# A change to a kernel

A Trainium2 kernel in raw Bass. Each change is traced through the code before it is run; then its result is given, and at the end why.

## The inputs

From the reference program:

~~~python
D_MODEL = 1024
BATCH = 1
SEQ = 1024
DEPTH = 2
N_TOKEN_MIXERS = 2
N_MLSTM_LAYERS = (DEPTH + N_TOKEN_MIXERS - 1) // N_TOKEN_MIXERS
N_POOL_LAYERS = DEPTH // N_TOKEN_MIXERS
EXPAND = 2
E_A = EXPAND * D_MODEL
N_HEADS_A = 8
DV_A = E_A // N_HEADS_A
DK_A = DV_A // 2
CONV_K = 4
CHUNK = 128
A_IN_COLS = 3 * E_A + 2 * N_HEADS_A
E_B = EXPAND * D_MODEL
POOL_WINDOWS = (2, 4, 8, 16)
N_GROUPS_B = len(POOL_WINDOWS)
CG_B = E_B // N_GROUPS_B
B_IN_COLS = 2 * E_B
LN_EPS = 1e-5
DEEPNORM_ALPHA = (2.0 * DEPTH) ** 0.25
DEEPNORM_BETA = (8.0 * DEPTH) ** -0.25
kernel_name = "hybrid_mlstm_multiscale_pool_deepnorm"
_drawn_inputs = setup_inputs
def setup_inputs(seed: int = 0) -> dict:
    key = jax.random.key(seed)
    ks = jax.random.split(key, 20)
    NA, NB, H = N_MLSTM_LAYERS, N_POOL_LAYERS, N_HEADS_A
    nrm = lambda k, shape, s: jax.random.normal(k, shape, jnp.float32) * s
    f_bias = jnp.broadcast_to(jnp.linspace(3.0, 6.0, H, dtype=jnp.float32), (NA, H))
    return {
        "x": nrm(ks[0], (BATCH, SEQ, D_MODEL), 1.0),
        "mlstm_w_in": nrm(ks[1], (NA, D_MODEL, A_IN_COLS), D_MODEL ** -0.5),
        "mlstm_conv_w": nrm(ks[2], (NA, CONV_K, E_A), CONV_K ** -0.5),
        "mlstm_conv_b": nrm(ks[3], (NA, E_A), 0.01),
        "mlstm_w_q": nrm(ks[4], (NA, H, DV_A, DK_A), DV_A ** -0.5),
        "mlstm_w_k": nrm(ks[5], (NA, H, DV_A, DK_A), DV_A ** -0.5),
        "mlstm_w_v": nrm(ks[6], (NA, H, DV_A, DV_A), DV_A ** -0.5),
        "mlstm_b_i": nrm(ks[7], (NA, H), 0.1),
        "mlstm_b_f": f_bias + nrm(ks[8], (NA, H), 0.1),
        "mlstm_norm_g": 1.0 + nrm(ks[9], (NA, E_A), 0.02),
        "mlstm_skip": 1.0 + nrm(ks[10], (NA, E_A), 0.02),
        "mlstm_w_out": nrm(ks[11], (NA, E_A, D_MODEL), (E_A ** -0.5) * DEEPNORM_BETA),
        "pool_w_in": nrm(ks[12], (NB, D_MODEL, B_IN_COLS), D_MODEL ** -0.5),
        "pool_w_group": nrm(ks[13], (NB, N_GROUPS_B, CG_B, CG_B), CG_B ** -0.5),
        "pool_scale": 1.0 + nrm(ks[14], (NB, E_B), 0.02),
        "pool_w_out": nrm(ks[15], (NB, E_B, D_MODEL), (E_B ** -0.5) * DEEPNORM_BETA),
        "post_ln_g": 1.0 + nrm(ks[16], (DEPTH, D_MODEL), 0.02),
        "post_ln_b": nrm(ks[17], (DEPTH, D_MODEL), 0.02),
    }
def setup_inputs(seed=0):
    import zlib
    import numpy as np
    out = dict(_drawn_inputs(seed))
    spreads = {}
    factors = {'mlstm_conv_b': 8.0,
     'mlstm_b_i': 64.0,
     'mlstm_norm_g': 31.357,
     'mlstm_skip': 29.076,
     'pool_scale': 27.288}
    for name, (base, spread) in spreads.items():
        noise = np.random.default_rng([zlib.crc32(name.encode()), seed]).standard_normal(out[name].shape)
        drawn = base * np.exp(spread * noise) if base else spread * noise
        out[name] = __import__('jax').numpy.asarray(drawn.astype(out[name].dtype))
    for name, factor in factors.items():
        out[name] = (out[name] * factor).astype(out[name].dtype)
    return out
~~~

## The kernel

This version passes the check below. Parts that the changes do not touch are left out, as marked.

~~~python
from contextlib import ExitStack
import numpy as np
import concourse.bass as bass
import concourse.mybir as mybir
from concourse.alu_op_type import AluOpType as ALU
ACT = mybir.ActivationFunctionType
F32 = mybir.dt.float32
F32R = mybir.dt.float32r
P = 128
S = 1024
D = 1024
E = 2048
HEADS = 8
# ... lines 14 to 18 left out
KT = D // P
ET = E // P
HALF = 512
SLOT = 1024
WINDOWS = (2, 4, 8, 16)
GROUPS = len(WINDOWS)
# ... lines 25 to 58 left out
UNITS = KT * GROUPS
WU_RING = 3
STAGES = 4
# ... lines 62 to 90 left out
def mix_loads(r):
    return [mix_place(n) for n in range(MIX_TICKS)].count(r)
# ... lines 93 to 110 left out
PAIRS = 4 * GROUPS
RING = 6
PRODUCTS = [(0, 1), (0, 2), (0, 7), (0, 6), (1, 1), (0, 5), (1, 2), (0, 3), (0, 4), (1, 6), (1, 7), (1, 5),
            *((p - back, q) for p in range(2, PAIRS)
              for back, q in ((0, 1), (1, 3), (0, 2), (1, 4), (0, 6), (0, 7), (0, 5))),
            (PAIRS - 1, 3), (PAIRS - 1, 4)]
AT = {pq: i for i, pq in enumerate(PRODUCTS)}
TICKS = len(PRODUCTS)
HI_TICK = [i - {6: 4, 7: 5, 5: 5}.get(q, RING) for i, (p, q) in enumerate(PRODUCTS)]
LO_TICK = [i - {6: 4, 7: 4, 5: 5}.get(q, RING) for i, (p, q) in enumerate(PRODUCTS)]
# ... lines 121 to 148 left out
    return sum(1 for _, s in OUT_LIST[:n + 1] if s < STEPS - 1)
COL_W, COL_B, COL_G, COL_SKIP = 0, 4 * ET, 5 * ET, 6 * ET
COL_SCALE, COL_LNG, COL_LNB = 7 * ET, 8 * ET, 8 * ET + KT
# ... lines 152 to 158 stand in the diff
FIX_SETS = GROUPS + sum(win - 1 for win in WINDOWS)
LATE = NC - 1
def a_loads(p):
# ... lines 162 to 164 left out
def formed(n):
    return by_vector(n), [by_vector(i) for i in range(n + 1)].count(by_vector(n))
# ... lines 167 to 169 left out
def build(nc, x, x_t, p_in, p_gates, p_cols, b_i, b_f, p_qkv, w_out, p_z, p_wu, p_wg, p_out, ln_g, ln_b, out):
# ... lines 171 to 174 left out
    folded = nc.dram_tensor("folded", (P, PAIRS // 2, 2, 2, 4, P), F32, kind="Internal").ap()
# ... lines 176 to 179 left out
    with ExitStack() as ctx:
# ... lines 181 to 279 left out
        with ExitStack() as own:
# ... lines 281 to 291 left out
            gate_b = sB("gate_b", [P, 2, HALF])
# ... lines 293 to 304 left out
        wide = pb("wide", [P, 4, HALF])
# ... lines 306 to 390 left out
        z_tanh = sem("z_tanh")
        z_gated = sem("z_gated")
# ... lines 393 to 420 left out
        v_low = sem("v_low")
        v_rounded = sem("v_rounded")
# ... lines 423 to 464 left out
        prod = sem("prod")
        snap, SNAP = s_high, NC * HEADS
        c11 = sem("c11")
# ... lines 468 to 475 stand in the diff
        wy_done = sem("wy_done")
        y7_in = sem("y7_in")
        w_summed = sem("w_summed")
# ... lines 479 to 489 left out
        fold_out = [sem(f"fold_out{c}") for c in range(STAGES)]
# ... lines 491 to 507 left out
        def link(eng, ins, s, value):
            ins.then_inc(s, 1)
            eng.wait_ge(s, value)
# ... lines 511 to 522 left out
        def block_raw(i):
            p, q = PRODUCTS[i]
# ... lines 525 to 540 left out
        def is_u(p):
            return p % 2 == 1
        def target(p, j, n):
            if is_u(p):
                return u_buf[:, j, PAD + n * HALF:PAD + (n + 1) * HALF]
            return zz[:, (p // 2) % 2, j, half(n)]
# ... lines 547 to 580 left out
        def _(sp):
# ... lines 582 to 664 left out
            def load_a(p, j):
                if p % 2:
                    for c in range(STAGES):
                        sp.wait_ge(fold_out[c], 32 * (p // 4 + 1))
                if p >= 2:
                    sp.wait_ge(blk_lo, AT[p - 2, 4 if j else 3] + 1)
                src = folded[:, p // 2, j, :, :, :] if p % 2 else p_z[p // 2, :, j, :, :, :]
                sp.dma_start(a_raw[:, p % 2, 2 * j:2 * j + 2, :],
                             src.rearrange("c h t f -> c h (t f)")).then_inc(a_in[p % 2][j], 16)
# ... lines 674 to 699 left out
            def store_fold(s):
                g, c = s // KT, s % KT
                sp.wait_ge(fold_taken, s + 1)
                sp.dma_start(folded[:, 2 * g:2 * g + 2, :, c // 4, c % 4, :].rearrange("c q j f -> c (q j) f"),
                             stage_of(s)[:, s % STAGES, :].rearrange("p (q f) -> p q f", q=4)
                             ).then_inc(fold_out[s % STAGES], 16)
# ... lines 706 to 781 left out
            def load_wy(n):
                q, s = OUT_LIST[n]
                raw, _, _ = wy_slot(n)
                if n < OUT_RING:
                    sp.wait_ge(prod, AT[PAIRS - 1, SLOT_FREE[n]] + 1)
# ... lines 787 to 838 left out
        def _(pool):
# ... lines 840 to 866 left out
            def sum_step(n, w, sums, done):
# ... lines 868 to 870 left out
                dst, src, adds = ((five, a21, False), (five, a22, True), (seven, a11, False), (seven, a21, True),
# ... lines 872 to 874 left out
                if adds:
                    pool.dma_start(dst, src, accum_op=ALU.add).then_inc(done, 16)
                else:
                    pool.dma_start(dst, src).then_inc(done, 16)
# ... lines 879 to 912 left out
            for c in range(STAGES):
                pool.wait_ge(fold_out[c], 16 * (UNITS // STAGES))
# ... lines 915 to 926 left out
        def _(act):
# ... lines 928 to 931 left out
            def operand_hi(n):
                b, part = x_piece(n)
                dst, src = ((xa[:, B11], xa_raw[:, T2_LO]), (xb[:, T1_HI], xa_raw[:, T1_LO]),
                            (xa[:, B21], xa_raw[:, T4_LO]), (xb[:, B22_HI], xa_raw[:, B22_LO]),
                            (xb[:, T3], xb_raw[:, T3 + 1]), (xb[:, T4_HI], xa_raw[:, T4_LO]),
                            (xb[:, T2_HI], xa_raw[:, T2_LO]), (xb[:, T1_HI], xa_raw[:, T1_LO]))[b]
                m = n % 2
                if b == 0:
                    act.wait_ge(x_tile_in[n], 16)
                elif b < 4:
                    act.wait_ge(x_late_in if (b, m) == (1, 1) else (xt_in[2], xt_in[1], xt_in[3])[b - 1], 16)
                else:
                    act.wait_ge(ax_sum, {4: 1 + m, 5: 7 + m, 6: 4 + 2 * m, 7: 3 + 2 * m}[b])
                if b >= 6:
                    act.wait_ge(in_prod, AT_A[1, QUARTER + 2] + 1)
                act.activation(dst[:, part, :], src[:, part, :], ACT.Copy).then_inc(ax_hi, 1)
# ... lines 948 to 974 left out
            def in_snapshot(p, q):
# ... lines 976 to 983 left out
                act.activation(in_target(p, j, n), wide[:, p % 2, :], ACT.Copy).then_inc(in_snap, 1)
            def in_copy(p, j, n):
                act.wait_ge(in_prod, AT_A[p, QUARTER + 2 * j + 1] + 1)
                act.activation(in_target(p, j, n), wide[:, 2 * j + n, :], ACT.Copy).then_inc(((in_c11, in_c12), (in_c21, in_c22))[j][n], 1)
            def in_upper_right(p):
# ... lines 989 to 991 left out
                if kind == O_OF:
                    act.wait_ge(z_gated, 4 * h + 4)
# ... lines 994 to 997 left out
            def tanh_z(h, n):
                ready, value, (j, m) = ((in_c11, 3 * h + 2, (0, 0)), (in_c22, 3 * h + 2, (1, 1)), (in_c21, 3 * h + 2, (1, 0)),
                                        (in_c12, 3 * h + 2, (0, 1)))[n]
                act.wait_ge(ready, value)
                if n >= 2:
                    act.wait_ge(z_gated, 4 * h + n - 1)
                elif n and h:
                    act.wait_ge(*h_stored(h - 1, 5))
                elif h:
                    act.wait_ge(z_gated, 4 * h - 1)
                dst = o_buf[:, 0, half(1)] if n % 2 else z_gate[:, :]
                act.activation(dst, z_buf[:, j, half(m)], ACT.Tanh, scale=0.5).then_inc(z_tanh, 1)
            def tanh_o(h, n):
                ready, (j, m) = ((in_c11, (0, 0)), (in_c22, (1, 1)), (in_c21, (1, 0)))[n]
                act.wait_ge(ready, 3 * h + 3)
                act.activation(o_buf[:, j, half(m)], o_buf[:, j, half(m)], ACT.Tanh, scale=0.5).then_inc(o_tanh, 1)
            def first_tap(h, j):
                if h == 0:
                    act.wait_ge(cols_in, 16)
                    act.wait_ge(vec_step, VEC_START)
                act.wait_ge(in_c21 if j else in_c11, 3 * h + 1)
                act.wait_ge(in_c22 if j else in_c12, 3 * h + 1)
                act.activation(xc_at(h, j), xm_at(h, j), ACT.Identity,
                               scale=cols[:, COL_W + 3 * ET + 2 * h + j:COL_W + 3 * ET + 2 * h + j + 1],
                               bias=cols[:, COL_B + 2 * h + j:COL_B + 2 * h + j + 1]).then_inc(conv_first, 1)
            def tanh_conv(h, j):
# ... lines 1024 to 1028 left out
                act.activation(conv_t[:, j, :], xc_at(h, j), ACT.Tanh).then_inc(conv_tanh, 1)
# ... lines 1030 to 1032 left out
            def skip_term(h, j):
# ... lines 1034 to 1038 left out
                act.activation(f_buf[:, j, :], xc_at(h, j), ACT.Identity, scale=cols[:, at:at + 1]).then_inc(skip_made, 1)
# ... lines 1040 to 1053 left out
            def round_v(h, n):
                if n == 0:
                    act.wait_ge(k_full, 2 * h + 2)
                else:
                    act.wait_ge(v_low, 3 * h + 3)
# ... lines 1059 to 1061 left out
                act.activation((to, hi)[n], raw, ACT.Copy).then_inc(v_rounded, 1)
            def take_q(h, n):
                act.wait_ge(q_full, 2 * h + n + 1)
                b = wide[:, ((h + 1) % 2, 2)[n], :]
                act.activation(qT[:, half(n)], b, ACT.Copy, scale=DK ** -0.5).then_inc(q_taken, 1)
# ... lines 1067 to 1071 left out
            def decay(h, c):
# ... lines 1073 to 1077 left out
                act.activation(wgt[:, :], m_bc[:, tile(c)], ACT.Exp, scale=-1.0, bias=gcol_at(c, 0, h)).then_inc(wgt_ready, 1)
            def weighted_k(h, c):
                act.wait_ge(s_full, NC * h + c + 1)
                act.activation(kw[:, :], ps_inter[:, 0:P], ACT.Identity, scale=gcol_at(c, 3, h))
                act.activation(kw_hi[:, :], ps_inter[:, 0:P], ACT.Identity, scale=gcol_at(c, 3, h)).then_inc(kw_made, 1)
# ... lines 1083 to 1094 left out
            def gate_rows(m):
                act.wait_ge(gate_in, 64)
                act.wait_ge(gates_full, 4)
                at = gate_group(2 + m)
                gate(act.activation(gate_rest[gate_group(m), 0:HALF], ps_state[at, :], ACT.Identity, bias=bias[at, :]))
# ... lines 1100 to 1110 left out
            def abs_log_gates():
                act.wait_ge(gate_in, 96)
                act.wait_ge(const_set, CONST_SETS)
                gate(act.activation(f_abs, f_row, ACT.Abs))
                gate(act.activation(f_abs, f_abs, ACT.Exp, scale=-1.0))
                gate(act.activation(f_abs, f_abs, ACT.Ln, bias=1.0))
                assert n[0] == ACT_LN
                act.preload_act_table(ACT.Tanh)
            def gate_weights():
                act.wait_ge(gate_vec, VEC_ROWS)
                gate(act.activation(inter, m_row, ACT.Exp, scale=-1.0, bias=m_prev))
                assert n[0] == ACT_EI
            def last_weights():
                gate(act.activation(floor, m_full, ACT.Exp, scale=-1.0))
                gate(act.activation(source, rest, ACT.Exp, bias=m_last))
                assert n[0] == ACT_ROWS
# ... lines 1127 to 1226 left out
            def first_layer_out():
# ... lines 1228 to 1245 left out
                tanh_z(last, 2)
                decay(last, 1)
                tanh_z(last, 3)
# ... lines 1249 to 1302 left out
            operand_hi(0)
            in_high(0)
            operand_hi(1)
            in_high(1)
            operand_hi(2)
            operand_hi(3)
            operand_hi(4)
            operand_hi(5)
            in_high(2)
            in_high(3)
            operand_hi(6)
            operand_hi(7)
            operand_hi(8)
            operand_hi(9)
            operand_hi(10)
# ... lines 1318 to 1323 stand in the diff
            in_copy(0, 1, 0)
            in_copy(0, 0, 1)
            first_tap(0, 1)
            first_tap(0, 0)
# ... lines 1328 to 1349 stand in the diff
            in_high(12)
            tanh_conv(0, 1)
            tanh_z(0, 1)
# ... lines 1353 to 1364 left out
            in_copy(1, 0, 1)
# ... lines 1366 to 1391 left out
            def norm_tile(t):
                act.wait_ge(ln_rstd, rstd_count(t) + 1)
                act.activation(acc[:, t, :], acc[:, t, :], ACT.Identity, scale=rstd[:, t:t + 1],
                               bias=small[:, 1, t:t + 1]).then_inc(ln_x, 1)
            def form_x(n):
                f = n % KT
                act.wait_ge(x1_full, n + 1)
                act.activation(x_form(n), x_bank(n), ACT.Identity,
                               scale=cols[:, COL_LNG + f:COL_LNG + f + 1],
                               bias=cols[:, COL_LNB + f:COL_LNB + f + 1]).then_inc(x1_taken[0], 1)
            def first_half_hi(n):
                by, count = formed(n)
                act.wait_ge(x1_taken[by], count)
                act.activation(xa[:, (B11, B21)[n // 4], n % 4, :], x_form(n), ACT.Copy).then_inc(x0_hi, 1)
            def combined_hi(n):
                q, m = X_SPLIT[n]
                dst, src, ready = {7: (xb[:, T3], xb_raw[:, T3 + 1], (0, m)), 6: (xb[:, T2_HI], xa_raw[:, T2_LO], (2, m)),
# ... lines 1409 to 1411 left out
                act.wait_ge(x_added, X_COMBINE.index(ready) + 1)
                act.activation(dst[:, :, part], src[:, :, part], ACT.Copy).then_inc(x_hi_done, 1)
            def unit_take(s):
                act.wait_ge(fold_full, s + 1)
                if s >= STAGES:
                    act.wait_ge(fold_out[s % STAGES], 16 * (s // STAGES))
                dst = stage if s >= KT else stage_first
                act.activation(dst[:, s % STAGES, :], spare_banks[spare_bank(("F", s))], ACT.Copy).then_inc(fold_taken, 1)
# ... lines 1420 to 1423 left out
            def block_hi(i):
                p, q = PRODUCTS[i]
# ... lines 1426 to 1434 left out
            def prepare(i):
                if i < len(STAGE):
                    kind, n = STAGE[i]
                    if kind == "K":
                        mw_high(n)
                    elif kind == "F" and n >= FIRST_UNITS:
                        if n % KT == 0:
# ... lines 1442 to 1447 stand in the diff
                    for t in range(4):
                        sum_squares(t, 0, squares_a[:, :])
                if kind == "F":
# ... lines 1451 to 1516 left out
                unit_take(31)
            mix_tail()
            def snapshot(t, p, q):
# ... lines 1520 to 1533 stand in the diff
                        act.wait_ge(pooled, POOLED + (p - 2 if q == 1 else p - 1))
                elif p >= 4:
                    act.wait_ge(y_made, Y_MADE + Y_PARTS * (p // 2 - 1))
                    act.wait_ge(*y_stored(p // 2 - 2, 1))
            def tick(t):
                p, q = PRODUCTS[t]
# ... lines 1540 to 1542 left out
                    snapshot(t, p, q)
                elif q == 3:
                    act.wait_ge(prod, t + 1)
# ... lines 1546 to 1561 stand in the diff
                raw, hi, _ = wy_slot(n)
                act.wait_ge(*slot_loads(n))
                act.activation(hi, raw, ACT.Copy).then_inc(wy_hi, 1)
            for t in range(TICKS):
# ... lines 1566 to 1568 left out
                if TICKS - 8 <= t < TICKS - 4:
                    wy_high(t - (TICKS - 8))
                elif t == TICKS - 3:
# ... lines 1572 to 1577 stand in the diff
                    sum_squares(n - OUT_AT[5] - 1, NC, squares_b)
            for t in range(4, LATE - 1):
                sum_squares(t, NC, squares_b)
        @block.vector
        def _(dve):
# ... lines 1583 to 1592 left out
            def operand_lo(n):
                b, part = x_piece(n)
                lo, raw, hi = ((xa[:, B11 + 1], xa_raw[:, T2_LO], xa[:, B11]),
                               (xb[:, T2_HI], xa_raw[:, T1_LO], xb[:, T1_HI]),
                               (xa[:, B21 + 1], xa_raw[:, T4_LO], xa[:, B21]),
                               (xa[:, B22_LO], xa_raw[:, B22_LO], xb[:, B22_HI]),
                               (xb[:, T3 + 1], xb_raw[:, T3 + 1], xb[:, T3]),
                               (xa[:, T4_LO], xa_raw[:, T4_LO], xb[:, T4_HI]),
                               (xa[:, T2_LO], xa_raw[:, T2_LO], xb[:, T2_HI]),
                               (xa[:, T1_LO], xa_raw[:, T1_LO], xb[:, T1_HI]))[b]
                dve.wait_ge(ax_hi, n + 1)
                dve.tensor_tensor(lo[:, part, :], raw[:, part, :], hi[:, part, :].bitcast(F32), ALU.subtract).then_inc(ax_lo, 1)
# ... lines 1605 to 1624 left out
            def in_low(i):
                if i >= TICKS_A:
                    return
                dve.wait_ge(in_hi, i + 1)
                p, q = PRODUCTS_A[i]
                if q == 6:
                    dve.wait_ge(in_add, 4 * (p - PLAIN) + 3)
                dve.tensor_tensor(inb[:, i % RING_A, 1, :], in_source(i), inb[:, i % RING_A, 0, :].bitcast(F32),
                                  ALU.subtract).then_inc(in_lo, 1)
# ... lines 1634 to 1657 left out
            def in_join(p, q):
# ... lines 1659 to 1663 left out
                dve.tensor_tensor(dst, wide[:, at, :], dst, op).then_inc(done, 1)
            def gate_out_z(h, n):
# ... lines 1666 to 1668 left out
                dve.scalar_tensor_tensor(out=z_buf[:, j, half(m)], in0=t, scalar=1.0, in1=z_buf[:, j, half(m)],
                                         op0=ALU.add, op1=ALU.mult).then_inc(z_gated, 1)
            def tap(h, j, i):
                w = HALO - i
                at = COL_W + w * ET + 2 * h + j
                if i == 1:
                    dve.wait_ge(conv_first, 2 * h + 2 - j)
                ins = dve.scalar_tensor_tensor(out=xc_at(h, j), in0=xm_at(h, j, i), scalar=cols[:, at:at + 1],
                                               in1=xc_at(h, j), op0=ALU.mult, op1=ALU.add)
                if i < HALO:
                    step(ins)
                else:
                    ins.then_inc(conv_ready, 1)
            def gate_conv(h, j):
                dve.wait_ge(conv_tanh, 2 * h + 2 - j)
                dve.scalar_tensor_tensor(out=xc_at(h, j), in0=conv_t[:, j, :], scalar=1.0, in1=xc_at(h, j),
                                         op0=ALU.add, op1=ALU.mult).then_inc(xc_ready, 1)
# ... lines 1686 to 1694 left out
            def low_qkv(h):
                dve.wait_ge(qkv_high, h + 1)
                dve.tensor_tensor(qkv[:, 1, :], qkv_raw[:, 1, :], qkv[:, 0, :].bitcast(F32), ALU.subtract
                                  ).then_inc(qkv_low, 1)
            def gcol_at(c, q, h):
                return gcol[:, q, h, c:c + 1]
            def weighted_q(h):
                dve.wait_ge(decay_in, 32 * (h + 1))
                dve.wait_ge(q_taken, 2 * (h + 1))
                dve.tensor_tensor(qw[:, :], qw[:, :], qT[:, :], ALU.mult).then_inc(qw_ready, 1)
            def weighted_s(h, c):
                dve.wait_ge(s_full, NC * h + c + 1)
                dve.wait_ge(wgt_ready, NC * h + c + 1)
                dve.tensor_tensor(sT[:, :], ps_s[:, 0:P], wgt[:, :], ALU.mult).then_inc(s_taken, 1)
            def low_v(h, n):
# ... lines 1710 to 1713 left out
                else:
                    dve.wait_ge(v_rounded, 2 * h + 1)
                    raw = v_at(h, 1)[:, :, 0:DV].rearrange("p (a b) d -> p a b d", b=2)
                    hi = lo = qkv[:, :, 0:2 * DV].rearrange("p a (b d) -> p a b d", b=2)
                dve.tensor_tensor(lo, raw, hi.bitcast(F32), ALU.subtract).then_inc(v_low, 1)
# ... lines 1719 to 1724 left out
            def scales(h, f):
# ... lines 1726 to 1728 left out
                step(dve.scalar_tensor_tensor(out=big, in0=num[:, part, DV], scalar=-1.0,
                                              in1=gcol[:, 2, h, part], op0=ALU.mult, op1=ALU.max), wait=False)
# ... lines 1731 to 1734 left out
                step(dve.tensor_tensor(r2, r, r, ALU.mult))
                step(dve.tensor_tensor(var, r2, mv[:, part, 1], ALU.mult))
                dve.tensor_scalar(var, var, EPS, None, ALU.add).then_inc(var_ready, 1)
            def norm_scale(h, f):
                part = slice(4 * f, 4 * f + 4)
                dve.wait_ge(rstd_ready, 2 * h + f + 1)
                step(dve.tensor_tensor(small[:, 2, part], small[:, 1, part], rstd[:, part], ALU.mult))
                dve.scalar_tensor_tensor(out=small[:, 0, part], in0=mv[:, part, 0], scalar=-1.0,
                                         in1=small[:, 2, part], op0=ALU.mult, op1=ALU.mult).then_inc(norm_ready, 1)
            def next_state(h, c):
# ... lines 1745 to 1747 left out
                else:
                    if (h, c) == (0, 1):
                        dve.wait_ge(wc_in, 16)
                    dve.scalar_tensor_tensor(out=state[:, :], in0=state[:, :], scalar=wc_bc[:, h * NC + c:h * NC + c + 1],
                                             in1=ps_state[:, 0:DV + 1], op0=ALU.mult, op1=ALU.add
# ... lines 1753 to 1756 left out
            def y_factor_o(h, m):
                part = (slice(None), m % 2, half(m // 2))
                ready, value = ((o_tanh, 3 * h + 1), (o_tanh, 3 * h + 3), (in_c12, 3 * h + 3), (o_tanh, 3 * h + 2))[m]
                dve.wait_ge(ready, value)
                dve.wait_ge(z_gated, 4 * h + (1, 3, 4, 2)[m])
                dve.scalar_tensor_tensor(out=o_buf[part], in0=o_buf[part], scalar=1.0, in1=z_buf[part],
                                         op0=ALU.add, op1=ALU.mult).then_inc(y_ready, 1)
            def y_factor_f(h, m):
                part = (slice(None), m % 2, half(m // 2))
                dve.wait_ge(skip_made, 2 * h + 2)
                dve.tensor_tensor(f_buf[part], f_buf[part], z_buf[part], ALU.mult).then_inc(y_ready, 1)
            def y_turned(h, m, b=None):
                j, n = m % 2, m // 2
                part = (slice(None), j, half(n))
                at = COL_G + 2 * h + j
# ... lines 1772 to 1774 left out
                dve.scalar_tensor_tensor(out=o_buf[part], in0=turned, scalar=cols[:, at:at + 1], in1=o_buf[part],
                                         op0=ALU.mult, op1=ALU.mult).then_inc(turn_taken, 1)
# ... lines 1777 to 1788 left out
            def gate_sum(m):
                dve.wait_ge(gate_act, m + 1)
                at = gate_group(m)
                gate(dve.tensor_tensor(kT[at, 0:HALF], ps_state[at, :], gate_rest[at, 0:HALF], ALU.add))
# ... lines 1793 to 1800 stand in the diff
                return row.rearrange("p (h c) -> p h c", c=NC)
            def log_gates():
                dve.wait_ge(const_set, CONST_SETS)
                dve.wait_ge(gate_act, ACT_LN)
                gate(dve.scalar_tensor_tensor(out=lf_row, in0=f_row, scalar=0.0, in1=f_abs,
                                              op0=ALU.min, op1=ALU.subtract))
                gate(dve.tensor_tensor_scan(bcum, ones, lf_row, 0.0, ALU.mult, ALU.add))
            def running_max():
                gate(dve.tensor_tensor(rest, i_row, bcum, ALU.subtract))
                gate(dve.tensor_tensor_scan(m_own, zeros, rest, -FAR, ALU.add, ALU.max))
                gate(dve.transpose(sum_end, bcum[:, CHUNK - 32:CHUNK]))
                gate(dve.transpose(max_end, m_own[:, CHUNK - 32:CHUNK]))
                gate(dve.tensor_copy(step_sum[:, :, 1:NC + 1], by_end(sum_end)))
                gate(dve.tensor_tensor(step_max[:, :, 1:NC + 1], by_end(sum_end), by_end(max_end), ALU.add))
                gate(dve.tensor_tensor_scan(start_flat, step_flat, max_flat, 0.0, ALU.add, ALU.max))
                gate(dve.tensor_copy(by_end(start_rows), m_start[:, :, 0:NC]))
                gate(dve.transpose(m_col, start_rows))
                gate(dve.tensor_scalar(m_row, m_own, m_prev, None, ALU.max))
                assert gates[0] == VEC_M
                gate(dve.tensor_tensor(m_full, bcum, m_row, ALU.add))
                gate(dve.tensor_scalar(m_last, m_row[:, CHUNK - 1:CHUNK], -1.0, None, ALU.mult))
                assert gates[0] == VEC_ROWS
# ... lines 1823 to 2060 left out
            operand_lo(0)
            in_low(0)
            operand_lo(1)
            in_low(1)
            operand_lo(2)
            operand_lo(3)
            operand_lo(4)
            operand_lo(5)
            in_low(2)
            in_low(3)
            operand_lo(6)
            operand_lo(7)
            operand_sum(0)
            operand_sum(1)
# ... lines 2075 to 2117 stand in the diff
            gate_conv(0, 1)
            gate_conv(0, 0)
            low_xm(0, 0)
# ... lines 2121 to 2152 left out
            def mix_in(q, i):
# ... lines 2154 to 2157 left out
                if q in (2, 7, 4):
                    dve.wait_ge(x_in[t // 4], 64)
                    ins = dve.scalar_tensor_tensor(out=part, in0=part, scalar=ALPHA, in1=mix_banks[i], op0=ALU.mult, op1=ALU.add)
                elif q == 3:
                    ins = dve.scalar_tensor_tensor(out=part, in0=part, scalar=ALPHA, in1=mix_banks[i], op0=ALU.mult, op1=ALU.add,
                                                   accum_out=small[:, n, t:t + 1])
                else:
                    ins = dve.scalar_tensor_tensor(out=part, in0=mix_banks[i], scalar=1.0 if q == 1 else -1.0, in1=part,
                                                   op0=ALU.mult, op1=ALU.add, accum_out=small[:, n, t:t + 1])
                ins.then_inc(mix_taken, 1)
            def mean(t, n):
# ... lines 2169 to 2172 left out
                dve.tensor_scalar(small[:, 2, t:t + 1], small[:, 0, t:t + 1], small[:, 1, t:t + 1],
                                  -1.0 / D, ALU.add, ALU.mult).then_inc(ln_mean, 1)
            def norm_tile(t):
                dve.wait_ge(ln_rstd, t + 1)
                dve.tensor_scalar(acc[:, t, :], acc[:, t, :], small[:, 2, t:t + 1],
                                  rstd[:, t:t + 1], ALU.add, ALU.mult).then_inc(ln_x, 1)
            def form_x(n):
                f = n % KT
                dve.wait_ge(x1_full, n + 1)
                dve.tensor_scalar(x_form(n), x_bank(n), cols[:, COL_LNG + f:COL_LNG + f + 1],
                                  cols[:, COL_LNB + f:COL_LNB + f + 1], ALU.mult, ALU.add).then_inc(x1_taken[1], 1)
# ... lines 2184 to 2192 left out
            def combine(n):
# ... lines 2194 to 2200 left out
                if w == 0:
                    for by in range(2):
                        dve.wait_ge(x1_taken[by], [by_vector(i) for i in range((m + 2) * KT)].count(by))
# ... lines 2204 to 2339 left out
            def join(p, q):
                at, (j, n), op, s, done = {2: (1, (0, 0), ALU.add, 1, c11), 4: (2, (1, 0), ALU.subtract, 2, c21),
                                           5: (2, (1, 1), ALU.subtract, 3, c22)}[q]
                dve.wait_ge(prod, AT[p, q] + 1)
# ... lines 2344 to 2353 stand in the diff
                src = u_buf[:, j, :]
                if n == 0:
                    if p == 1:
# ... lines 2357 to 2359 left out
                    if j == 0:
                        dve.wait_ge(c11, p + 1)
                        dve.wait_ge(c12_copied, p // 2 + 1)
                    else:
                        dve.wait_ge(c21, p + 1)
                        dve.wait_ge(c22, p + 1)
                sums = wins[j][:, PAD:PAD + S]
                if n == 0:
                    back = PAD - WINDOWS[g]
                    step(dve.tensor_tensor_scan(sums, src[:, PAD:PAD + S], src[:, back:back + S], 0.0, ALU.add,
                                                ALU.subtract))
                elif n == 1:
                    head_part = wins[j][:, PAD:2 * PAD]
                    step(dve.tensor_tensor(head_part, head_part, head_fix[:, g, :], ALU.mult))
                elif n == 2:
                    dve.scalar_tensor_tensor(out=sums, in0=sums, scalar=1.0 / WINDOWS[g],
# ... lines 2376 to 2382 stand in the diff
                                             op0=ALU.mult, op1=ALU.mult).then_inc(y_made, 1)
                else:
                    y_difference(p // 2, 5 if j == 0 else (7, 6, 4)[n - 4])
# ... lines 2386 to 2391 left out
            def windows_at(t):
                for p in range(1, PAIRS - 1, 2):
# ... lines 2394 to 2398 left out
            def tick(t):
                p, q = PRODUCTS[t]
                if (p, q) == (0, 5):
                    for part in (7, 6, 3):
                        add(1, part)
                elif (p, q) == (1, 2):
# ... lines 2405 to 2415 stand in the diff
                if p and q == 5 and p + 1 < PAIRS:
                    for part in (7, 6, 3):
# ... lines 2418 to 2425 stand in the diff
                    return
                raw, hi, lo = wy_slot(n)
                dve.wait_ge(wy_hi, n + 1)
                dve.tensor_tensor(lo, raw, hi.bitcast(F32), ALU.subtract).then_inc(wy_lo, 1)
            def gain(t):
                link(dve, dve.scalar_tensor_tensor(out=acc[:, t, :], in0=acc[:, t, :], scalar=ALPHA,
                                                   in1=gb_first[:, 0, :], op0=ALU.mult, op1=ALU.mult),
                     acc_gain, 2 * t + 1)
                link(dve, dve.scalar_tensor_tensor(out=acc[:, t, :], in0=gb_first[:, 1, :], scalar=ALPHA,
                                                   in1=acc[:, t, :], op0=ALU.mult, op1=ALU.add),
                     acc_gain, 2 * t + 2)
            def product_in(q, i):
# ... lines 2438 to 2442 left out
                dve.scalar_tensor_tensor(out=acc[:, t, half(n)], in0=product_bank(q, i),
                                         scalar=-1.0 if q in (5, 6) else 1.0, in1=acc[:, t, half(n)],
                                         op0=ALU.mult, op1=ALU.add, accum_out=small[:, n, t:t + 1]).then_inc(out_taken, 1)
            def norm_out(t):
                dve.wait_ge(ln_squares, NC + t + 1)
                step(dve.scalar_tensor_tensor(out=acc[:, t, :], in0=acc[:, t, :], scalar=small[:, 2, t:t + 1],
                                              in1=gb_last[:, 0, :], op0=ALU.add, op1=ALU.mult))
                dve.wait_ge(ln_rstd, rstd_count(NC + t))
                dve.scalar_tensor_tensor(out=acc[:, t, :], in0=acc[:, t, :], scalar=rstd[:, t:t + 1],
                                         in1=gb_last[:, 1, :], op0=ALU.mult, op1=ALU.add).then_inc(ln_done, 1)
# ... lines 2453 to 2460 left out
            window(PAIRS - 1, 0, 0)
            window(PAIRS - 1, 0, 1)
            wy_low(5)
            window(PAIRS - 1, 0, 2)
            window(PAIRS - 1, 0, 3)
            tick(TICKS - 1)
            window(PAIRS - 1, 0, 4)
            window(PAIRS - 1, 1, 0)
            window(PAIRS - 1, 1, 1)
            wy_low(6)
            window(PAIRS - 1, 1, 2)
            window(PAIRS - 1, 1, 3)
            wy_low(7)
            for n in range(4, 7):
                window(PAIRS - 1, 1, n)
# ... lines 2476 to 2503 left out
            def scaled(t, cols, done):
                dve.scalar_tensor_tensor(out=acc[:, t, cols], in0=acc[:, t, cols], scalar=rstd[:, t:t + 1],
                                         in1=gb_last[:, 1, cols], op0=ALU.mult, op1=ALU.add).then_inc(done, 1)
# ... lines 2507 to 2529 left out
        def _(pe):
# ... lines 2531 to 2562 left out
            def quarter(i, n, ready=None):
                for t in range(4):
                    if ready is not None and t % 2 == 0:
                        pe.wait_ge(ax_lo, ready + t // 2 + 1)
# ... lines 2567 to 2652 left out
            def query_or_key(h, w, banks, taken, full):
                for n, b in enumerate(banks):
                    for s, value in taken[n]:
                        pe.wait_ge(s, value)
# ... lines 2657 to 2671 left out
            def outputs(h, c):
                pe.wait_ge(chunk_low, NC * h + c + 1)
                hi, lo = v_hi_at(h, c), v_lo_at(c)
                if c == 0:
                    pe.wait_ge(v_taken, 4 * (h + 1))
                    pe.wait_ge(v_low, 3 * h + 2)
# ... lines 2678 to 2682 left out
                if c == 4:
                    pe.wait_ge(v_rounded, 2 * h + 2)
# ... lines 2685 to 2745 left out
            def evicted(kind, n):
# ... lines 2747 to 2750 left out
                else:
                    by, count = formed(n)
                    pe.wait_ge(x1_taken[by], count)
# ... lines 2754 to 2770 left out
            def fold(s, ts):
# ... lines 2772 to 2774 left out
                for t in ts:
                    if (s, t) == (UNITS - KT, 2):
# ... lines 2777 to 2828 left out
            def bank_ready(p, q):
# ... lines 2830 to 2833 left out
                elif (p, q) == (1, 2):
                    pe.wait_ge(mix_taken, 4 * len(MIX_ORDER))
                elif q == 1 and p >= 2:
# ... lines 2837 to 2843 stand in the diff
                    pe.wait_ge(c11, p - 1)
                elif q == 7 and p > 1:
                    pe.wait_ge(c21, p - 1)
                elif q == 4:
# ... lines 2848 to 2854 stand in the diff
                else:
                    pe.wait_ge(out_taken, 4 * turn_of({6: 1, 7: 2, 4: 7, 5: 6, 3: 5}[q]) + i + 1)
            def out_group(ticks):
# ... lines 2858 to 2871 left out
            for i, (p, q) in enumerate(PRODUCTS):
# ... lines 2873 to 2883 left out
                if (p, q) == (PAIRS - 1, 5):
                    out_group(OUT_GROUPS[0])
                elif (p, q) == (PAIRS - 1, 3):
# ... lines 2887 to 2890 left out
def by_pair(w):
    return w.reshape(2, 4, P, PAIRS // 2, 2, P).transpose(3, 2, 4, 0, 1, 5)
# ... lines 2893 to 2902 left out
def unit_weights(w_u):
    return w_u.reshape(KT, P, GROUPS, 4, P).transpose(2, 0, 4, 3, 1).reshape(UNITS, P, HALF)
def group_weights(w_group):
    return w_group.reshape(GROUPS, 4, P, CG).transpose(0, 2, 1, 3).reshape(GROUPS, P, 4 * CG)
def kernel(**inputs):
# ... lines 2908 to 2910 left out
    given = {name: np.asarray(value) for name, value in inputs.items()}
    one = {name: value if name in _KEEP_LAYER_AXIS else value[0] for name, value in given.items()}
# ... lines 2913 to 2923 left out
    for name, value in laid.items():
        a = np.ascontiguousarray(value)
# ... lines 2926 to 2931 left out
~~~

## The check

Each version is built for the chip and then run in the instruction-level simulator with its race detector on. The run must end, and the outputs must be finite and agree with the reference within bounds. A version can fail by a data race, a semaphore race, a deadlock, NaN or inf, wrong values, a read of memory that it has not written, or a refusal by the build. The simulator fills memory that was never written with NaN and refuses most reads of bytes that still belong to an earlier tile. The race detector takes semaphore waits and drains, with what follows from them, as order. Queue order serves between TensorE's matmuls and transposes, except in the row-tile case below; on another engine it does not order a compute instruction's write after an earlier compute instruction's read, whatever the distance. It also counts as data races, when nothing orders them, two engines on one PSUM bank and 32-partition quadrant, reads included; two matmuls from different row tiles of one tiling mode into one bank and quadrant; and two Pool instructions in which different Q7 cores both read or both write the same 16 partitions, the cores being counted from each operand's start partition. A wait on an engine's compute instruction covers its earlier compute instructions. Most reads of SBUF or PSUM bytes last written under another tensor's name are refused, padding included.

## Change 1, to the kernel above

~~~diff
--- before.py
+++ after.py
@@ -152,7 +152,7 @@
 COLS = COL_LNB + KT
 ACT_LN, ACT_EI, ACT_ROWS = 5, 6, 8
 VEC_SUM, VEC_M, VEC_ROWS = 2, 14, 16
-VEC_START = 4
+VEC_START = 3
 GATES = 2 * HEADS
 COLUMNS = 32
 CONST_SETS = 10
@@ -468,8 +468,7 @@
         c21 = sem("c21")
         c22 = sem("c22")
         c12_copied = sem("c12_copied")
-        gate_tanh, GATE_TANH = v_rounded, 2 * HEADS
-        gate_used, GATE_USED = v_low, 3 * HEADS
+        z_gated, Z_GATED = v_rounded, 2 * HEADS
         pads_set = sem("pads_set")
         pooled, POOLED = k_low, (NC - 1) * HEADS
         y_made, Y_MADE = chunk_low, NC * HEADS
@@ -1318,6 +1317,8 @@
             high_qkv(0)
             in_high(4)
             in_high(5)
+            gate_rows(0)
+            gate_rows(1)
             in_copy(0, 0, 0)
             in_high(6)
             in_copy(0, 1, 1)
@@ -1328,22 +1329,20 @@
             operand_hi(11)
             operand_hi(12)
             in_high(7)
-            gate_rows(0)
-            gate_rows(1)
+            abs_log_gates()
             in_high(8)
             in_high(9)
-            abs_log_gates()
             operand_hi(13)
+            in_copy(1, 0, 0)
+            gate_weights()
+            last_weights()
             operand_hi(14)
             operand_hi(15)
             in_high(10)
-            gate_weights()
-            last_weights()
-            in_copy(1, 0, 0)
             operand_hi(16)
-            operand_hi(17)
             in_copy(1, 1, 0)
             in_copy(1, 1, 1)
+            operand_hi(17)
             in_snapshot(2, 1)
             tanh_z(0, 0)
             in_high(11)
@@ -1442,6 +1441,7 @@
                             group_hi(n // KT)
                         unit_hi(n)
             first_layer_out()
+            act.preload_act_table(ACT.Silu)
             for i in range(EXPLICIT, MIX_TAIL):
                 kind, n = STAGE[i]
                 if i == STEP["K", MIX_END[6]] + 1:
@@ -1520,14 +1520,8 @@
                 act.wait_ge(prod, t + 1)
                 n, dst = {1: (1, target(p, 0, 0)), 6: (2, target(p, 1, 0)), 5: (3, target(p, 1, 1))}[q]
                 act.activation(dst, wide[:, p % 2, :], ACT.Copy).then_inc(snap, 1)
-            def tanh_z(p, n, src):
-                count = 2 * p + n
-                if count >= 2:
-                    act.wait_ge(gate_used, GATE_USED + count - 1)
-                else:
-                    for c in range(STAGES):
-                        act.wait_ge(fold_out[c], 16 * (UNITS // STAGES))
-                act.activation(gate_b[:, count % 2, :], src, ACT.Tanh, scale=0.5).then_inc(gate_tanh, 1)
+            def gate_z(dst, src):
+                act.activation(dst, src, ACT.Silu).then_inc(z_gated, 1)
             def free_target(p, q):
                 if is_u(p):
                     if p > 1:
@@ -1546,16 +1540,16 @@
                     if is_u(p):
                         act.activation(target(p, 0, 1), wide[:, p % 2, :], ACT.Copy).then_inc(c12_copied, 1)
                     else:
-                        tanh_z(p, 2, wide[:, p % 2, :])
+                        gate_z(target(p, 0, 1), wide[:, p % 2, :])
                 for i, at in enumerate(HI_TICK):
                     if at == t:
                         block_hi(i)
                 if t:
                     p0, q0 = PRODUCTS[t - 1]
                     if not is_u(p0) and q0 in (2, 5, 4):
-                        n, s, (i, h) = {2: (0, c11, (0, 0)), 5: (1, c22, (1, 1)), 4: (3, c21, (1, 0))}[q0]
-                        act.wait_ge(s, p0 + 1)
-                        tanh_z(p0, n, target(p0, i, h))
+                        ready, (i, h) = {2: (c11, (0, 0)), 5: (c22, (1, 1)), 4: (c21, (1, 0))}[q0]
+                        act.wait_ge(ready, p0 + 1)
+                        gate_z(target(p0, i, h), target(p0, i, h))
             def wy_high(n):
                 if n >= OUT_TICKS:
                     return
@@ -1572,6 +1566,8 @@
                     wy_high(4)
             for n in range(5, OUT_AHEAD):
                 wy_high(n)
+            for c in range(STAGES):
+                act.wait_ge(fold_out[c], 16 * (UNITS // STAGES))
             for n in range(OUT_TICKS):
                 wy_high(n + OUT_AHEAD)
                 if n > OUT_AT[5] and n - OUT_AT[5] - 1 < 4:
@@ -1793,8 +1789,7 @@
             def scale_columns():
                 dve.wait_ge(const_set, CONST_SETS)
                 dve.wait_ge(cols_in, 16)
-                for a, b, f in ((COL_W, COL_G, 0.5), (COL_G, COL_SKIP, 0.25), (COL_SKIP, COL_SCALE, 0.5),
-                                (COL_SCALE, COL_LNG, 0.5)):
+                for a, b, f in ((COL_W, COL_G, 0.5), (COL_G, COL_SKIP, 0.25), (COL_SKIP, COL_SCALE, 0.5)):
                     step(dve.tensor_scalar(cols[:, a:b], cols[:, a:b], f, None, ALU.mult))
                 assert steps[0] == VEC_START
             def by_end(row):
@@ -2075,43 +2070,43 @@
             dve.wait_ge(gates_full, 4)
             operand_lo(8)
             operand_lo(9)
+            in_low(4)
+            gate_sum(0)
+            gate_sum(1)
             operand_sum(2)
             operand_sum(3)
             operand_sum(4)
             operand_sum(5)
+            in_low(5)
             scale_columns()
             operand_lo(10)
             operand_sum(6)
-            in_low(4)
             operand_sum(7)
-            low_qkv(0)
             tap(0, 1, 1)
-            in_low(5)
             operand_lo(11)
-            gate_sum(0)
-            gate_sum(1)
             in_low(6)
             in_low(7)
             operand_lo(12)
             tap(0, 1, 2)
             tap(0, 1, 3)
             in_sum(2, 0)
+            log_gates()
+            running_max()
             in_low(8)
+            operand_lo(13)
+            low_qkv(0)
             in_low(9)
             tap(0, 0, 1)
-            log_gates()
-            running_max()
             in_sum(2, 1)
-            tap(0, 0, 2)
-            operand_lo(13)
+            operand_lo(14)
+            operand_lo(15)
             in_sum(2, 2)
             in_low(10)
             in_sum(2, 3)
-            operand_lo(14)
-            operand_lo(15)
+            operand_lo(16)
+            tap(0, 0, 2)
+            operand_lo(17)
             tap(0, 0, 3)
-            operand_lo(16)
-            operand_lo(17)
             in_low(11)
             in_low(12)
             gate_columns()
@@ -2344,10 +2339,6 @@
                 dve.wait_ge(snap, SNAP + snap_turn(p, s))
                 dst = target(p, j, n)
                 dve.tensor_tensor(dst, pair_banks[p % 2][at], dst, op).then_inc(done, 1)
-            def gate_z(p, n, dst, src):
-                dve.wait_ge(gate_tanh, GATE_TANH + 2 * p + n + 1)
-                dve.scalar_tensor_tensor(out=dst, in0=gate_b[:, (2 * p + n) % 2, :], scalar=1.0, in1=src,
-                                         op0=ALU.add, op1=ALU.mult).then_inc(gate_used, 1)
             def window(p, j, n):
                 g, k = p // 4, p - 1 + j
                 wins = (win_a, win_b)
@@ -2376,7 +2367,7 @@
                                              in1=src[:, PAD:PAD + S], op0=ALU.mult, op1=ALU.subtract).then_inc(pooled, 1)
                 elif n == 3:
                     y = zz[:, (p // 2) % 2, j, :]
-                    dve.wait_ge(gate_used, GATE_USED + 2 * p + 2)
+                    dve.wait_ge(z_gated, Z_GATED + 2 * p + 2)
                     dve.wait_ge(pooled, POOLED + k + 1)
                     dve.scalar_tensor_tensor(out=y, in0=sums,
                                              scalar=cols[:, COL_SCALE + k:COL_SCALE + k + 1], in1=y,
@@ -2405,11 +2396,6 @@
                     add(1, 5)
                 if q in (2, 4, 5):
                     join(p, q)
-                if t > 1:
-                    p0, q0 = PRODUCTS[t - 2]
-                    if not is_u(p0) and q0 in (2, 5, 4):
-                        n, (i, h) = {2: (0, (0, 0)), 5: (1, (1, 1)), 4: (3, (1, 0))}[q0]
-                        gate_z(p0, n, target(p0, i, h), target(p0, i, h))
                 for i, at in enumerate(LO_TICK):
                     if at == t >= 0:
                         block_lo(i)
@@ -2418,8 +2404,6 @@
                         add(p + 1, part)
                 elif q == 1 and p > 1:
                     add(p, 5)
-                if q == 3 and not is_u(p):
-                    gate_z(p, 2, target(p, 0, 1), wide[:, p % 2, :])
                 windows_at(t)
             def wy_low(n):
                 if n >= OUT_TICKS:
@@ -2837,7 +2821,7 @@
                     if is_u(p):
                         pe.wait_ge(c12_copied, (p - 2) // 2 + 1)
                     else:
-                        pe.wait_ge(gate_used, GATE_USED + 2 * (p - 2) + 3)
+                        pe.wait_ge(z_gated, Z_GATED + 2 * (p - 2) + 3)
                 elif q in (6, 5, 3):
                     pe.wait_ge(snap, SNAP + snap_turn(p, {6: 1, 5: 2, 3: 3}[q]))
                 elif q == 2 and p:
@@ -2848,7 +2832,7 @@
                     pe.wait_ge(c22, p + 1)
             def product_bank_free(q, i):
                 if q in (1, 2):
-                    s, value = ((None, None), (None, None), (c11, PAIRS - 1), (gate_used, GATE_USED + 2 * (PAIRS - 2) + 3),
+                    s, value = ((None, None), (None, None), (c11, PAIRS - 1), (z_gated, Z_GATED + 2 * (PAIRS - 2) + 3),
                                 (c21, PAIRS - 1), (c11, PAIRS), (c12_copied, PAIRS // 2), (c21, PAIRS))[4 * (q == 2) + i]
                     if s is not None:
                         pe.wait_ge(s, value)
~~~

### Trace

1. Hunks in order.
- `VEC_START` goes from 4 to 3.
- `gate_tanh` and `gate_used` are removed, and `z_gated, Z_GATED = v_rounded, 2 * HEADS` is added in `build`.
- ACT start: `gate_rows`, `abs_log_gates`, `gate_weights`, `last_weights`, `in_copy(1, 0, 0)` and `operand_hi(17)` move.
- ACT: `preload_act_table(ACT.Silu)` is added after `first_layer_out()`.
- ACT: the second layer's `tanh_z(p, n, src)` becomes `gate_z(dst, src)` with Silu, incrementing `z_gated`. The `fold_out` waits leave that function.
- ACT `tick`: q == 3 and the q 2/5/4 gates write zz directly.
- ACT: `fold_out` waits are put before the `OUT_TICKS` loop.
- DVE: `scale_columns` drops the COL_SCALE halving.
- DVE start order: `gate_sum`, `log_gates`, `running_max`, `low_qkv`, the taps and `operand_lo` calls move.
- DVE: `gate_z` and its two callers go; `window` n == 3 waits on `z_gated`.
- PE: `bank_ready` and `product_bank_free` wait on `z_gated`.

2. `VEC_START`. `scale_columns` now loops over three tuples, and each calls `step` once, so `assert steps[0] == VEC_START` sees 3, provided nothing stepped before. The old pair was 4 and 4, so nothing did, and no stepping call moved ahead of it: `gate_sum` uses `gate`, not `step`. ACT waits `vec_step` >= 3 in `first_tap(0, 1)`, after all three scalings. Closed.

3. Arithmetic of the gate. Before, (tanh(z/2) + 1) * z = 2 * silu(z), with the scale columns halved. Now silu(z) is used with unhalved scale columns. The product is the same. Closed.

4. Counts on the new second-layer semaphore, if it started at Z_GATED = 16. For block 0 the gates fall at ticks 2 (q 2), 6 (q 5), 7 (q 3) and 9 (q 4), so q 3 is the third. PE's wait at (2, 1) is Z + 2*0 + 3 = 19, which is the third, the bank read of `wide[:, 0, :]`. In `window(1, j, 3)` the wait is Z + 4 = 20, all four gates of block 0. For p = 3 it is Z + 8, blocks 0 and 2. The tail value 2 * 14 + 3 = 31 is the third gate of block 14. The last total is Z + 32. The counts are sound if the base is 16.

5. Is the base 16? The name `z_gated` is not new. Earlier in `build`, at the same indentation, stands `z_gated = sem("z_gated")`, and the first layer uses it. DVE's `gate_out_z` ends with `.then_inc(z_gated, 1)`. ACT's first-layer `tanh_z(h, n)` waits `act.wait_ge(z_gated, 4 * h + n - 1)`. The o path waits `act.wait_ge(z_gated, 4 * h + 4)`, and `y_factor_o` waits `dve.wait_ge(z_gated, 4 * h + (1, 3, 4, 2)[m])`.

6. Which object do those lines see? They are nested functions of `build`, traced in blocks that come after all the semaphore definitions. A nested function reads the enclosing variable when it runs. By then `z_gated` has been rebound to `v_rounded`. No printed line in these functions binds a local `z_gated`. So every first-layer `z_gated` increment and wait falls on the semaphore `v_rounded`, and the semaphore named "z_gated" is never touched by them.

7. Who increments `v_rounded` now? `round_v` on ACT, two per head (its waiters use 2h + 1 and 2h + 2), and `gate_out_z` on DVE, four per head by the old 4h + 4 counts. That is 6 per head, or 48 at the end of the first layer instead of 16.

8. Head 0. `tanh_z(0, 2)` waits `z_gated` >= 1, meant to say that `gate_out_z(0, 0)` has read `z_gate`, which `tanh_z(0, 2)` overwrites. Now the first `round_v` increment also counts towards it. Conversely, `low_v`'s other branch waits `dve.wait_ge(v_rounded, 2 * h + 1)` = 1 before it reads `qkv`, which ACT rounds into. DVE's own `gate_out_z` increments can meet that. The value of PE's `pe.wait_ge(v_rounded, 2 * h + 2)` = 2 at c == 4 can be reached by two z gates with no rounding done. The positions of `round_v` among the gates in the left-out lines decide which increment is met in a given run. They do not restore the old meaning of each value: two engines increment one counter, gated on different producers (`k_full`/`v_low` against `z_tanh`).

9. Head 1 and beyond. `low_v(1, ·)` waits 3. After head 0 the counter can already be at 6. So the wait says nothing about head 1's `round_v`. `tanh_z(1, 0)` waits 4 * 1 - 1 = 3, meant for three z gates, and two roundings plus one gate meet it. Both a semaphore race and data races follow.

10. Second layer. Final first-layer value 48 exceeds Z_GATED + 31 = 47, so PE's bank waits and DVE's `window` wait pass at once. The `window` multiply's own wait then does not order its read of zz after ACT's Silu. This comes later in time.

11. Deadlock from the shared counter? Values only grow faster, so no `>=` wait starves. Closed for this cause.

12. Early reorder. DVE already waits `gates_full` >= 4 before `operand_lo(8)`, ahead of `in_low(4)`, so ACT's earlier `gate_rows` adds no need for later DVE work. ACT's `gate_weights` waits for `running_max`, which needs `abs_log_gates`, issued earlier on ACT, and DVE work up to `in_sum(2, 0)`. `in_copy(1, 0, 0)` now precedes `gate_weights`, and its `AT_A` index is left out, so that edge cannot be closed on the page. No cycle is visible.

13. `fold_out` waits. They guarded `gate_b` against stage stores. `gate_b` is no longer written in the second layer by the printed code, and the waits now stand before `sum_squares(..., squares_b)`. Where `squares_b` lies is left out. `act.preload_act_table(ACT.Silu)` comes while Copy activations follow; the Trainium skill's ScalarE page says cheap functions such as copy appear in every set. Its list of functions includes Silu, so the op is legal.

14. Ranking. The rebinding of `z_gated` is certain on every schedule, since it is Python name binding. It first touches head 0, where one counter takes increments from ACT and DVE, and waits of 1 to 4 count both. Data races follow from the same fault, and wrong values would come after. The natural first report is a wait that different increments can meet. A data race on `z_gate` or `qkv` is the near alternative.

Verdict before the run: it fails with a semaphore race (chance of passing: 3 in 100).

### Result

The version failed with a data race.

~~~text
RaceCondition: Single-core race (core 0)
READ(o_buf) without proper synchronization with prior op WRITE(o_buf) which is Activation instruction #833, but this READ is only synchronized with Activation instructions through #828.
Prior Instruction I-3921 : ACT Activation wait:S[v_rounded]>=30 out=[dt.float32@o_buf_set+512:[[2048, 128], [1, 512]]] in=[dt.float32@z_buf_set+512:[[2048, 128], [1, 512]], 0, 0.5, 0] func=ActivationFunctionType.Tanh  update:S[z_tanh]++1
Current Instruction I-7532 : DVE TensorScalarPtr wait:S[z_tanh]>=30 out=[dt.float32@z_buf_set+1536:[[2048, 128], [1, 512]]] in=[dt.float32@o_buf_set+512:[[2048, 128], [1, 512]], 1, dt.float32@z_buf_set+1536:[[2048, 128], [1, 512]]] op0=AluOpType.add reverse0=False op1=AluOpType.mult reverse1=False apply_transpose=False is_tensor_scalar_addr=False is_scalar_tensor_tensor=True is_tensor_tensor_scan=False negate_second_output=False  update:S[v_rounded]++1
~~~

## Trying a fix

Steps 5 to 9 found it. The wait `v_rounded`>=30 is `tanh_z(7, 3)`'s 4 * 7 + 2; `round_v` increments help to meet it, so `o_buf` can be overwritten before `gate_out_z(7, 1)` reads it. The second layer needs its own Python name.

~~~diff
--- before.py
+++ after.py
@@ -469,5 +469,5 @@
         c22 = sem("c22")
         c12_copied = sem("c12_copied")
-        z_gated, Z_GATED = v_rounded, 2 * HEADS
+        silu_gated, Z_GATED = v_rounded, 2 * HEADS
         pads_set = sem("pads_set")
         pooled, POOLED = k_low, (NC - 1) * HEADS
@@ -1522,5 +1522,5 @@
                 act.activation(dst, wide[:, p % 2, :], ACT.Copy).then_inc(snap, 1)
             def gate_z(dst, src):
-                act.activation(dst, src, ACT.Silu).then_inc(z_gated, 1)
+                act.activation(dst, src, ACT.Silu).then_inc(silu_gated, 1)
             def free_target(p, q):
                 if is_u(p):
@@ -2368,5 +2368,5 @@
                 elif n == 3:
                     y = zz[:, (p // 2) % 2, j, :]
-                    dve.wait_ge(z_gated, Z_GATED + 2 * p + 2)
+                    dve.wait_ge(silu_gated, Z_GATED + 2 * p + 2)
                     dve.wait_ge(pooled, POOLED + k + 1)
                     dve.scalar_tensor_tensor(out=y, in0=sums,
@@ -2822,5 +2822,5 @@
                         pe.wait_ge(c12_copied, (p - 2) // 2 + 1)
                     else:
-                        pe.wait_ge(z_gated, Z_GATED + 2 * (p - 2) + 3)
+                        pe.wait_ge(silu_gated, Z_GATED + 2 * (p - 2) + 3)
                 elif q in (6, 5, 3):
                     pe.wait_ge(snap, SNAP + snap_turn(p, {6: 1, 5: 2, 3: 3}[q]))
@@ -2833,5 +2833,5 @@
             def product_bank_free(q, i):
                 if q in (1, 2):
-                    s, value = ((None, None), (None, None), (c11, PAIRS - 1), (z_gated, Z_GATED + 2 * (PAIRS - 2) + 3),
+                    s, value = ((None, None), (None, None), (c11, PAIRS - 1), (silu_gated, Z_GATED + 2 * (PAIRS - 2) + 3),
                                 (c21, PAIRS - 1), (c11, PAIRS), (c12_copied, PAIRS // 2), (c21, PAIRS))[4 * (q == 2) + i]
                     if s is not None:
~~~

First-layer gates return to the semaphore `z_gated`. `v_rounded` ends that layer at 2 * HEADS = 16, so the Silu counts of step 4 hold, all incremented by ACT. The main risk is a second fault hidden so far: the `fold_out` waits moved past the ticks, and whether an earlier ACT write touches the staged bytes rests on left-out layout lines. The counts of the second layer are otherwise consistent, so a pass is likely. Chance of passing: 84 in 100.

The patched version passed the check.

The run confirms the separate name: the message is gone and the check passes, though the patched version was not run on a chip. The patch cures the fault and adds no wait. It gives up no part of the change; the Silu gates and the reordered start stay. Giving the second layer a semaphore of its own, with a base of 0, should also serve if one is free; that was not run. The moved `fold_out` waits passed with the rest and are not proven alone.

## Why change 1 failed

The rule that decides the case comes from the code: a nested Python function reads an enclosing name when it runs, so it sees the last binding that `build` made. A wait protects an earlier read only if its value cannot be reached before the increment that follows that read.

Before the change, the first layer's gates had a semaphore to themselves. The wait of `tanh_z(h, 3)` for 4h + 2 then meant that two gates of head h had finished, the second of which reads `o_buf[:, 0, half(1)]`.

A chip could be harmed. Its engines are ordered only by semaphores, and where `tanh_z(7, 3)` writes first, the gate reads the wrong tanh.

The trace in hindsight. Step 14 went wrong: "The natural first report is a wait that different increments can meet." It ranked by the shared counter in head 0 without comparing the later wait values with the total of finished increments. Seven heads' 28 gates and 14 roundings make 42, so in head 7 a wait for 4h + 2 is simply void, and what is left is a plain data race. Step 9 also claimed that a semaphore race follows; the run reported none. Step 8 considered the `z_gate` overwrite and passed over the `o_buf` one in `tanh_z(h, 3)`. Why earlier heads were not reported first is not shown; other waits likely ordered them.

Step 10's conclusion holds for the top value too. `window(15, j, 3)` waits 16 + 32 = 48, which the stale total of 48 just meets, so it passes at once too. The failing run stopped before that second-layer fault. The patched version lacks it, because there `v_rounded` enters the second layer at 16.

Steps 5 to 7 found the real cause.

To carry over. When a change gives a semaphore alias a name, look for that name earlier in the same function and in nested functions that read it late. Then compare each wait's value with the merged count: a value already passed before the increment it is meant for does not order that increment, and a data race is left wherever nothing else orders the two accesses.
